# A change to a kernel

A Trainium2 kernel in Tile for eight cores. Each change is traced through the code before it is run; then its result is given, and at the end why.

## The inputs

From the reference program:

~~~python
D_MODEL = 1024
BATCH = 1
SEQ = 256
DEPTH = 1
D_MIX = D_MODEL
MOBA_HEADS = 8
MOBA_HEAD_DIM = 64
MOBA_WIDTH = MOBA_HEADS * MOBA_HEAD_DIM
MOBA_BLOCK = 256
MOBA_TOPK = 3
MOBA_QCHUNK = 128
ROPE_THETA = 500000.0
ROPE_DIM = MOBA_HEAD_DIM // 4
DN_HEADS = 4
DN_KEY_DIM = 128
DN_VAL_DIM = 128
DN_QK_WIDTH = DN_HEADS * DN_KEY_DIM
DN_WIDTH = DN_HEADS * DN_VAL_DIM
DN_CONV = 4
DN_CONV_CH = 2 * DN_QK_WIDTH + DN_WIDTH
DN_CHUNK = 64
IN_SPLITS = (MOBA_WIDTH, MOBA_WIDTH, MOBA_WIDTH, MOBA_WIDTH,
             DN_QK_WIDTH, DN_QK_WIDTH, DN_WIDTH, DN_WIDTH, DN_HEADS, DN_HEADS)
D_IN = sum(IN_SPLITS)
NORM_EPS = 1e-6
NEG_INF = -1e30
kernel_name = "hymba_moba_gated_deltanet_layer"
_drawn_inputs = setup_float32
def setup_float32(seed: int = 0) -> dict:
    key = jax.random.key(0)
    ks = jax.random.split(key, 12)
    f32 = jnp.float32
    nrm = lambda k_, shape: jax.random.normal(k_, shape, f32)
    x = nrm(ks[0], (BATCH, SEQ, D_MODEL))
    c = nrm(ks[1], (BATCH, D_MODEL))
    ada_w = nrm(ks[2], (DEPTH, D_MODEL, 3 * D_MODEL)) * (0.5 * D_MODEL ** -0.5)
    ada_b = 0.01 * nrm(ks[3], (DEPTH, 3 * D_MODEL))
    pre_norm_w = 1.0 + 0.02 * nrm(ks[4], (DEPTH, D_MODEL))
    post_norm_w = 1.0 + 0.02 * nrm(ks[5], (DEPTH, D_MODEL))
    w_in = nrm(ks[6], (DEPTH, D_MODEL, D_IN)) * D_MODEL ** -0.5
    conv_w = nrm(ks[7], (DEPTH, DN_CONV, DN_CONV_CH)) * DN_CONV ** -0.5
    a_log = jnp.log(jax.random.uniform(ks[8], (DEPTH, DN_HEADS), f32, 1.0, 16.0))
    dt = jnp.exp(jax.random.uniform(ks[9], (DEPTH, DN_HEADS), f32, math.log(0.001), math.log(0.1)))
    dt_bias = dt + jnp.log(-jnp.expm1(-dt))
    dn_norm_w = 1.0 + 0.02 * nrm(ks[10], (DEPTH, DN_VAL_DIM))
    w_out = nrm(ks[11], (DEPTH, D_MIX, D_MODEL)) * D_MIX ** -0.5
    return {"x": x, "c": c, "ada_w": ada_w, "ada_b": ada_b, "pre_norm_w": pre_norm_w,
            "post_norm_w": post_norm_w, "w_in": w_in, "conv_w": conv_w, "a_log": a_log,
            "dt_bias": dt_bias, "dn_norm_w": dn_norm_w, "w_out": w_out}
def setup_float32(seed=0):
    import zlib
    import numpy as np
    out = dict(_drawn_inputs(seed))
    spreads = {}
    factors = {'ada_b': 4.716, 'pre_norm_w': 6.122, 'post_norm_w': 22.603, 'dn_norm_w': 27.97}
    for name, (base, spread) in spreads.items():
        noise = np.random.default_rng([zlib.crc32(name.encode()), seed]).standard_normal(out[name].shape)
        drawn = base * np.exp(spread * noise) if base else spread * noise
        out[name] = __import__('jax').numpy.asarray(drawn.astype(out[name].dtype))
    for name, factor in factors.items():
        out[name] = (out[name] * factor).astype(out[name].dtype)
    return out
def setup_inputs():
    return {k: jnp.asarray(v).astype(jnp.bfloat16) for k, v in setup_float32(0).items()}
~~~

## The kernel

This version passes the check below.

~~~python
import numpy as np
import ml_dtypes
import concourse.bass as bass
from concourse import mybir
BF = mybir.dt.bfloat16
F32 = mybir.dt.float32
ACT = mybir.ActivationFunctionType
OP = mybir.AluOpType
AX = mybir.AxisListType
GROUPS = [list(range(8))]
NEG = -1e30
def input_shard_spec():
    eight = ("core_a", "core_b", "hbm")
    return {"c": (None, eight), "ada_w": (None, eight, None)}
def _consts():
    i = np.arange(128)
    r, c = i[:, None], i[None, :]
    ident = np.eye(128)
    upper = (r <= c).astype(np.float64)
    same = (r // 16) == (c // 16)
    bd = same.astype(np.float64)
    m_in = (same & (r > c)).astype(np.float64)
    m_int = (same & (r < c)).astype(np.float64)
    m_off = (~same & (r > c)).astype(np.float64)
    m_caus = np.where(r >= c, 0.0, NEG)
    i16 = ((i[:, None] % 16) == np.arange(16)[None, :]).astype(np.float64)
    perm = np.zeros((128, 128))
    for base in (0, 64):
        for a in range(8):
            perm[base + a + 8, base + a] = 1.0
            perm[base + a, base + a + 8] = 1.0
    blk = ((r % 32) == (c % 32)).astype(np.float64)
    t = np.arange(256, dtype=np.float64)
    inv = np.power(500000.0, -np.arange(0, 16, 2, dtype=np.float64) / 16.0)
    ang = t[None, :] * inv[:, None]
    cos = np.ones((128, 256))
    sin = np.zeros((128, 256))
    for base in (0, 64):
        cos[base : base + 8] = np.cos(ang)
        cos[base + 8 : base + 16] = np.cos(ang)
        sin[base : base + 8] = -np.sin(ang)
        sin[base + 8 : base + 16] = np.sin(ang)
    a = np.concatenate([upper, 1.0 - upper, -upper, m_in, m_int, m_off, bd, i16], axis=1)
    b = np.concatenate([m_caus, perm, blk, cos, sin], axis=1)
    f = lambda z: z.astype(ml_dtypes.bfloat16)
    return f(ident), f(a), f(b)
def kernel(tc, ins, outs):
    nc = tc.nc
    out = outs[0]
    ci, ca, cbm = _consts()
    ci_d = nc.inline_tensor(ci, name="ci")
    ca_d = nc.inline_tensor(ca, name="ca")
    cb_d = nc.inline_tensor(cbm, name="cbm")
    PE, DVE, SC, GP = nc.tensor, nc.vector, nc.scalar, nc.gpsimd
    ld = nc.sync.dma_start
    with tc.sbuf_pool(name="sb", bufs=1) as sb, tc.psum_pool(name="ps", bufs=1) as psp, tc.manual_schedule():
        bk = [psp.tile([128, 512], F32, name=f"bank{i}") for i in range(8)]
        def st(shape, dt=BF, name=None):
            return sb.tile(list(shape), dt, name=name)
        def mm(o, l, r, a=True, z=True, **kw):
            PE.matmul(o, lhsT=l, rhs=r, start=a, stop=z, **kw)
        wz = st([128, 512], name="wz")
        DVE.memset(wz[:], 0.0)
        def warm(b, n):
            for _ in range(n):
                mm(b[:], wz[:, 0:128], wz[:])
        def coll(out_t):
            h = tc.collective(replica_groups=GROUPS, shared_outs=[out_t], sems=1)
            return h, h.__enter__()
        ada = st([128, 3072], name="ada")
        ld(out=ada[:, 0:1024], in_=ins["ada_w"][0, :, 0:1024])
        c_sb = st([128, 1], name="c_sb")
        SC.dma_start(out=c_sb[:], in_=ins["c"][0, :].rearrange("(p o) -> p o", o=1))
        ld(out=ada[:, 1024:2048], in_=ins["ada_w"][0, :, 1024:2048])
        SC.preload_act_table_set("natural_log_exp_and_others")
        x_sb = st([128, 2, 1024], name="x_sb")
        xr = ins["x"][0, :, :].rearrange("(t p) d -> p t d", p=128)
        ld(out=x_sb[:, 0, :], in_=xr[:, 0, :])
        ld(out=x_sb[:, 1, :], in_=xr[:, 1, :])
        Ic = st([128, 128], name="Ic")
        ld(out=Ic[:], in_=ci_d[:, :])
        I = Ic[:]
        rows = st([44, 128], name="rows")
        ld(out=rows[12:36, :], in_=ins["ada_b"][0, :].rearrange("(m p) -> m p", p=128))
        ld(out=rows[36:44, :], in_=ins["pre_norm_w"][0, :].rearrange("(m p) -> m p", p=128))
        pid = nc.sync.partition_id()
        par = pid % 2
        hd = pid // 2
        h128 = hd * 128
        wr = ins["w_in"][0, :, :].rearrange("(c p) n -> p c n", p=128)
        wg = st([128, 8, 5], name="wg")
        A = st([128, 912], name="A")
        Bc = st([128, 896], name="Bc")
        w1 = st([128, 8, 384], name="w1")
        w2 = st([128, 8, 128], name="w2")
        w3 = st([128, 8, 192], name="w3")
        wo = st([128, 8, 1024], name="wo")
        xg = st([128, 256], name="xg")
        mhalf = st([128, 2], F32, name="mhalf")
        GP.memset(mhalf[:], -0.5)
        phalf = st([128, 2], F32, name="phalf")
        GP.memset(phalf[:], 0.5)
        epsx = st([128, 1], F32, name="epsx")
        GP.memset(epsx[:], 1e-6)
        one1 = st([128, 1], name="one1")
        GP.memset(one1[:], 1.0)
        ONE1 = one1[:]
        mq = st([128, 256], name="mq")
        mk = st([128, 256], name="mk")
        GP.memset(mq[64:128, :], 0.0)
        GP.memset(mk[64:128, :], 0.0)
        pad = st([128, 3, 259], name="pad")
        GP.memset(pad[:, :, 0:3], 0.0)
        mall = st([128, 8, 16], F32, name="mall")
        h1, cc1 = coll(mall[:])
        gpid = GP.partition_id()
        ghd = gpid // 2
        gh128 = ghd * 128
        dpar = DVE.partition_id() % 2
        cw3 = ins["conv_w"][0, :, :].rearrange("t (g n) -> t g n", g=3)
        GP.dma_start(out=rows[0:12, :], in_=cw3[:, :, bass.ds(gh128, 128)])
        adt = st([128, 2], name="adt")
        GP.dma_start(out=adt[:, 0:1], in_=ins["a_log"][:, bass.ds(ghd, 1)].to_broadcast([128, 1]))
        GP.dma_start(out=adt[:, 1:2], in_=ins["dt_bias"][:, bass.ds(ghd, 1)].to_broadcast([128, 1]))
        UPP, LOW, NUPP = A[:, 0:128], A[:, 128:256], A[:, 256:384]
        M_IN, M_INT, M_OFF, BD = A[:, 384:512], A[:, 512:640], A[:, 640:768], A[:, 768:896]
        I16 = A[:, 896:912]
        M_CAUS, PERM, BLK = Bc[:, 0:128], Bc[:, 128:256], Bc[:, 256:384]
        COS, SIN = Bc[:, 384:640], Bc[:, 640:896]
        ec = st([128, 1], F32, name="ec")
        SC.activation(ec[:], c_sb[:], ACT.Exp, scale=-1.0)
        DVE.tensor_scalar(ec[:], ec[:], 1.0, None, OP.add)
        DVE.reciprocal(ec[:], ec[:])
        scb = st([128, 1], name="scb")
        DVE.tensor_tensor(scb[:], ec[:], c_sb[:], OP.mult)
        pmod = bk[4]
        warm(bk[7], 7)
        for m in range(16):
            mm(pmod[:, m : m + 1], ada[:, 128 * m : 128 * m + 128], scb[:])
        mpart = st([128, 16], F32, name="mpart")
        hold = DVE.tensor_copy(mpart[:], pmod[:, 0:16])
        ssx = st([128, 2], F32, name="ssx")
        junk = st([128, 1024], F32, name="junk")
        junk2 = st([128, 1024], F32, name="junk2")
        rsx = st([128, 2], F32, name="rsx")
        lnx = st([128, 2], F32, name="lnx")
        dgx = st([128, 2, 128], name="dgx")
        def xln(t):
            SC.activation(lnx[:, t : t + 1], ssx[:, t : t + 1], ACT.Ln, scale=1.0 / 1024, bias=bx[:, t : t + 1])
            SC.activation(rsx[:, t : t + 1], lnx[:, t : t + 1], ACT.Exp, scale=-0.5)
        def xmm(t):
            for c in range(8):
                o = 256 * (c % 2) + 128 * t
                mm(bk[c // 2][:, o : o + 128], x_sb[:, t, 128 * c : 128 * c + 128], dgx[:, t, :])
        warm(bk[7], 6)
        inc = cc1.remote_dma_broadcast_einops(mall[:], mpart[:], remote_sem=cc1.sems[0], repeat="R p f -> S p R f")
        first = ld(out=wg[:], in_=wr[:, :, bass.ds(hd + 4096, 5)])
        tc.add_manual_dep(
            first.ins, hold.ins.name,
            mybir.DependencyInfo(mybir.DependencyClass.Sync, mybir.DependencyReason.DATA), reason="order",
        )
        ld(out=w1[:, 0:4, 0:128], in_=wr[:, 0:4, bass.ds(h128 + 2560, 128)])
        ld(out=w1[:, 4:8, 0:128], in_=wr[:, 4:8, bass.ds(h128 + 2560, 128)])
        ld(out=w1[:, :, 256:384], in_=wr[:, :, bass.ds(h128 + 3072, 128)])
        ld(out=A[:, 0:384], in_=ca_d[:, 0:384])
        ld(out=A[:, 384:912], in_=ca_d[:, 384:912])
        ld(out=w2[:, :, 0:64], in_=wr[:, :, bass.ds(pid * 64, 64)])
        ld(out=w2[:, :, 64:128], in_=wr[:, :, bass.ds(pid * 64 + 512, 64)])
        ld(out=Bc[:], in_=cb_d[:, :])
        ld(out=w1[:, :, 128:256], in_=wr[:, :, bass.ds(h128 + 2048, 128)])
        ld(out=w3[:, :, 0:64], in_=wr[:, :, bass.ds(pid * 64 + 1024, 64)])
        ld(out=w3[:, :, 64:128], in_=wr[:, :, bass.ds(pid * 64 + 1536, 64)])
        ld(out=w3[:, :, 128:192], in_=wr[:, :, bass.ds(pid * 64 + 3584, 64)])
        dnw = st([128, 1], name="dnw")
        ld(out=dnw[64:128, :], in_=ins["dn_norm_w"][0, bass.ds(par * 64, 64)].rearrange("(p o) -> p o", o=1))
        ld(out=ada[:, 2048:3072], in_=ins["ada_w"][0, :, 2048:3072])
        wsrc = ins["w_out"][0, :, :].rearrange("(s r p) n -> s p r n", s=2, p=64)
        ld(out=wo[0:64, :, :], in_=wsrc[0])
        for g in range(4):
            ld(out=xg[32 * g : 32 * g + 32, :], in_=ins["x"][0, bass.ds(pid * 32, 32), 256 * g : 256 * g + 256])
        pnw = st([128, 256], name="pnw")
        for g in range(4):
            ld(
                out=pnw[32 * g : 32 * g + 32, :],
                in_=ins["post_norm_w"][:, 256 * g : 256 * g + 256].to_broadcast([32, 256]),
            )
        cc1.wait_inc(cc1.sems[0], inc, acquire=[mall[:]])
        h1.__exit__(None, None, None)
        msum = st([128, 16], F32, name="msum")
        bx = st([128, 2], F32, name="bx")
        cut = [576, 560]
        rms = lambda t: SC.activation(
            junk[:, 0 : cut[t]], x_sb[:, t, 0 : cut[t]], ACT.Square, accum_out=ssx[:, t : t + 1]
        )
        def rms2(t):
            z = x_sb[:, t, cut[t] : 1024]
            DVE.scalar_tensor_tensor(
                junk2[:, cut[t] : 1024], z, 1.0, z, OP.mult, OP.mult, accum_out=bx[:, t : t + 1]
            )
            DVE.tensor_scalar(bx[:, t : t + 1], bx[:, t : t + 1], 1.0 / 1024, 1e-6, OP.mult, OP.add)
        rms(0)
        rms2(0)
        GP.tensor_scalar(rsx[:, 0:1], ssx[:, 0:1], 1.0 / 1024, bx[:, 0:1], OP.mult, OP.add)
        GP.tensor_tensor(rsx[:, 0:1], rsx[:, 0:1], mhalf[:, 0:1], OP.pow)
        rms(1)
        rms2(1)
        xln(1)
        DVE.tensor_scalar(dgx[:, 0, :], I, rsx[:, 0:1], None, OP.mult)
        prow = bk[4][:, 64:108]
        mm(prow, rows[:], I[0:44, 0:44])
        pc = st([128, 44], F32, name="pc")
        DVE.tensor_copy(pc[:], prow)
        DVE.tensor_reduce(msum[:], mall[:].rearrange("p r f -> p f r"), AX.X, OP.add)
        DVE.tensor_scalar(dgx[:, 1, :], I, rsx[:, 1:2], None, OP.mult)
        DVE.tensor_tensor(msum[:], msum[:], pc[:, 12:28], OP.add)
        xmm(0)
        xmm(1)
        DVE.scalar_tensor_tensor(msum[:, 8:16], msum[:, 8:16], 1.0, pc[:, 36:44], OP.add, OP.mult)
        ea = st([128, 1], F32, name="ea")
        SC.activation(ea[:], adt[:, 0:1], ACT.Exp)
        dtf = st([128, 1], F32, name="dtf")
        GP.tensor_copy(dtf[:], adt[:, 1:2])
        dgw = st([128, 12, 128], name="dgw")
        def tap(j):
            GP.tensor_scalar(dgw[:, j, :], I, pc[:, j : j + 1], None, OP.mult)
        for g3 in (1, 2):
            for t in range(4):
                tap(3 * t + g3)
        tap(0)
        tap(3)
        hT = st([128, 8, 256], name="hT")
        pg = bk[5]
        pk, pv, pq = bk[6][:, 0:256], bk[7][:, 0:256], bk[7][:, 256:512]
        order = [0, 2, 1, 3, 4, 6, 5, 7]
        for n, c in enumerate(order):
            src = bk[c // 2][:, 256 * (c % 2) : 256 * (c % 2) + 256]
            sc, sh = msum[:, 8 + c : 9 + c], msum[:, c : c + 1]
            if n % 2 == 0:
                DVE.tensor_scalar(hT[:, c, :], src, sc, sh, OP.mult, OP.add)
            else:
                SC.activation(hT[:, c, :], src, ACT.Identity, scale=sc, bias=sh)
            for t in range(2):
                mm(
                    pg[:, 8 * t : 8 * t + 5], hT[:, c, 128 * t : 128 * t + 128], wg[:, c, :],
                    n == 0 and t == 0, n == 7 and t == 1,
                )
            mm(pk, w1[:, c, 0:128], hT[:, c, :], n == 0, n == 7)
        def proj_f(p, w, lo, c0=0, c1=8):
            for c in range(c0, c1):
                mm(p, w[:, c, lo : lo + 128], hT[:, c, :], c == 0, c == 7)
        def conv(o, j, t0=0, t1=4):
            for t in range(t0, t1):
                mm(o, dgw[:, 3 * t + [2, 1, 0][j], :], pad[:, j, t : t + 256], t == 0, t == 3)
        ck, cv, cq = bk[4][:, 0:256], bk[6][:, 0:256], bk[7][:, 256:512]
        pgv = pg[:, 0:16].rearrange("p (t f) -> p t f", t=2)
        au = st([128, 2], F32, name="au")
        u = st([128, 2], F32, name="u")
        beta = st([128, 2], F32, name="beta")
        SC.activation(au[:], pgv[:, :, 4], ACT.Abs, bias=dtf[:])
        SC.activation(u[:], pgv[:, :, 4], ACT.Identity, bias=dtf[:])
        SC.activation(au[:], au[:], ACT.Exp, scale=-1.0)
        SC.activation(beta[:], pgv[:, :, 0], ACT.Exp, scale=-1.0)
        SC.activation(au[:], au[:], ACT.Ln, bias=1.0)
        SC.preload_act_table_set("exp_and_others")
        DVE.tensor_copy(pad[:, 1, 3:259], pk)
        proj_f(pv, w1, 256, 0, 4)
        conv(ck, 1)
        proj_f(pv, w1, 256, 4, 5)
        g = st([128, 2], F32, name="g")
        gh = st([128, 2], name="gh")
        gl = st([128, 2], name="gl")
        DVE.tensor_scalar(u[:], u[:], 0.0, ea[:], OP.max, OP.mult)
        DVE.scalar_tensor_tensor(g[:], au[:], ea[:], u[:], OP.mult, OP.add)
        DVE.scalar_tensor_tensor(gh[:], au[:], ea[:], u[:], OP.mult, OP.add)
        DVE.tensor_tensor(gl[:], g[:], gh[:], OP.subtract)
        DVE.tensor_scalar(beta[:], beta[:], 1.0, None, OP.add)
        DVE.reciprocal(beta[:], beta[:])
        wide = lambda z: z.to_broadcast([128, 128])
        pX = bk[1]
        for b in range(2):
            o = pX[:, 128 * b : 128 * b + 128]
            for i, gg in enumerate((gh, gl)):
                mm(o, wide(gg[:, b : b + 1]), UPP, i == 0, False)
                mm(o, NUPP, wide(gg[:, b : b + 1]), False, i == 1)
        proj_f(pv, w1, 256, 5, 8)
        pm = bk[5][:, 256:512]
        proj_f(pm, w2, 0, 0, 3)
        th = [st([128, 256], F32, name=f"th{j}") for j in range(3)]
        act = st([128, 3, 256], name="act")
        vT, kT, qT = act[:, 0, :], act[:, 1, :], act[:, 2, :]
        aX = st([128, 256], F32, name="aX")
        SC.activation(th[1][:], ck, ACT.Tanh, scale=0.5)
        SC.activation(aX[:], pX[:, 0:256], ACT.Abs)
        DVE.scalar_tensor_tensor(kT, th[1][:], 1.0, ck, OP.add, OP.mult)
        E = st([128, 2, 128], name="E")
        fl = lambda z: z.rearrange("p a b -> p (a b)")
        SC.activation(fl(E[:]), aX[:], ACT.Exp, scale=-1.0)
        SC.copy(pad[:, 0, 3:259], pv)
        pA = bk[2]
        k0, k1 = kT[:, 0:128], kT[:, 128:256]
        mm(pA[:, 0:128], k0, k0)
        mm(pA[:, 128:256], k1, k1)
        mm(pA[:, 256:384], k1, k0)
        ksq = st([128, 256], name="ksq")
        DVE.tensor_tensor(ksq[:], kT, kT, OP.mult)
        pS = bk[3][:, 64:66]
        for t in range(2):
            mm(pS[:, t : t + 1], ksq[:, 128 * t : 128 * t + 128], ONE1)
        pR, pT, pC = bk[0][:, 0:128], bk[0][:, 128:256], bk[0][:, 384:386]
        for i, gg in enumerate((gh, gl)):
            mm(pR, wide(gg[:, 0:1]), LOW, i == 0, i == 1)
        for i, gg in enumerate((gh, gl)):
            mm(pT, wide(gg[:, 1:2]), UPP, i == 0, i == 1)
        for i, gg in enumerate((gh, gl)):
            mm(pC[:, 0:1], UPP, gg[:, 1:2], i == 0, i == 1)
        for i, gg in enumerate((gh, gl)):
            mm(pC[:, 1:2], LOW, gg[:, 0:1], i == 0, i == 1)
        proj_f(pm, w2, 0, 3, 6)
        bc2 = lambda m: m.unsqueeze(1).to_broadcast([128, 2, 128])
        DIN = st([128, 2, 128], name="DIN")
        DOFF = st([128, 2, 128], name="DOFF")
        DVE.tensor_tensor(DIN[:], E[:], bc2(M_IN), OP.mult)
        sk = st([128, 2], F32, name="sk")
        K = st([128, 2, 128], name="K1")
        T = st([128, 2, 128], name="T1")
        ss = st([128, 2], F32, name="ss")
        pAd = pA[:, 0:256].rearrange("p (a b) -> p a b", a=2)
        DVE.tensor_scalar(sk[:], pS, 4e-6, None, OP.add)
        DVE.tensor_tensor(K[:], pAd, DIN[:], OP.mult)
        DVE.reciprocal(ss[:], sk[:])
        DVE.scalar_tensor_tensor(ss[:], ss[:], -1.0, beta[:], OP.mult, OP.mult)
        cb = st([128, 2], F32, name="cb")
        SC.activation(cb[:], pC, ACT.Copy, scale=-1.0)
        s_ = lambda b: ss[:, b : b + 1]
        sbc = ss[:].unsqueeze(2).to_broadcast([128, 2, 128])
        bT, bK, bR, bY = bk[1], bk[4], bk[3], bk[2]
        def scaled(T):
            DVE.tensor_tensor(T[:], bT[:, 0:256].rearrange("p (a b) -> p a b", a=2), sbc, OP.mult)
        for b in range(2):
            mm(bT[:, 128 * b : 128 * b + 128], K[:, b, :], I)
        scaled(T)
        DVE.tensor_tensor(DOFF[:], E[:], bc2(M_OFF), OP.mult)
        KO = st([128, 2, 128], name="KO")
        DVE.tensor_tensor(KO[:], pAd, DOFF[:], OP.mult)
        proj_f(pm, w2, 0, 6, 8)
        proj_f(pq, w1, 128, 0, 3)
        tap(6)
        tap(9)
        bs = st([128, 2], F32, name="bs")
        GP.tensor_scalar(bs[:], sk[:], 0.25, None, OP.mult)
        GP.tensor_tensor(bs[:], bs[:], phalf[:], OP.pow)
        DX = st([128, 256], name="DX")
        SC.activation(DX[:, 0:128], pR, ACT.Exp, scale=-1.0, bias=cb[:, 0:1])
        SC.activation(DX[:, 128:256], pT, ACT.Exp, scale=-1.0, bias=cb[:, 1:2])
        qk = st([128, 256], name="qk")
        SC.copy(qk[:], pm)
        qc = st([128, 256], name="qc")
        rt = st([128, 256], name="rt")
        qp = st([128, 256], name="qp")
        GP.tensor_tensor(qc[:], qk[:], COS, OP.mult)
        DTm = st([128, 3, 128], name="DTm")
        def tk_mm(T, K, wantT=True):
            if wantT:
                for b in range(2):
                    mm(bT[:, 128 * b : 128 * b + 128], K[:, b, :], T[:, b, :])
            for b in range(2):
                mm(bK[:, 128 * b : 128 * b + 128], T[:, b, :], K[:, b, :])
        def tk_ev(i):
            K = st([128, 2, 128], name=f"K{i}")
            T = st([128, 2, 128], name=f"T{i}")
            SC.copy(fl(K[:]), bK[:, 0:256])
            scaled(T)
            return T, K
        def rt_mm(K, RT):
            for b in range(2):
                mm(bR[:, 16 * b : 16 * b + 16], K[:, b, :], RT(b))
        def rt_ev(RT, nm):
            r = st([128, 2, 16], name=nm)
            for b in range(2):
                DVE.scalar_tensor_tensor(r[:, b, :], bR[:, 16 * b : 16 * b + 16], s_(b), RT(b), OP.mult, OP.add)
            return r
        ptm = bk[0][:, 0:384]
        def proj_t(t, c0=0, c1=8):
            for c in range(c0, c1):
                mm(ptm[:, 192 * t : 192 * t + 192], hT[:, c, 128 * t : 128 * t + 128], w3[:, c, :], c == 0, c == 7)
        tk_mm(T, K)
        rt_mm(K, lambda b: I16)
        conv(cv, 0, 0, 2)
        prm = bk[5][:, 0:256]
        mm(prm, PERM, qk[:])
        conv(cv, 0, 2, 4)
        T2, K2 = tk_ev(2)
        RT1 = rt_ev(lambda b: I16, "RT1")
        SC.copy(qp[:], prm)
        GP.tensor_tensor(rt[:], qp[:], SIN, OP.mult)
        SC.activation(th[0][:], cv, ACT.Tanh, scale=0.5)
        GP.tensor_tensor(mq[0:64, :], qc[0:64, :], rt[0:64, :], OP.add)
        GP.tensor_tensor(mk[0:64, :], qc[64:128, :], rt[64:128, :], OP.add)
        GP.tensor_tensor(DTm[:, 0::2, :], E[:], bc2(UPP), OP.mult)
        GP.tensor_copy(DTm[:, 1, :], DX[:, 128:256])
        dnc = st([128, 1], F32, name="dnc")
        GP.memset(dnc[0:64, :], 0.5)
        GP.tensor_scalar(dnc[64:128, :], dnw[64:128, :], -0.5 * 128**0.5, None, OP.mult)
        cf32 = st([128, 256], F32, name="cf32")
        GP.tensor_copy(cf32[:, 0:128], I)
        GP.tensor_copy(cf32[:, 128:256], BLK)
        IF, BLKF = cf32[:, 0:128], cf32[:, 128:256]
        tk_mm(T2, K2)
        rt_mm(K2, lambda b: RT1[:, b, :])
        proj_f(pq, w1, 128, 3, 7)
        T4, K4 = tk_ev(4)
        RT2 = rt_ev(lambda b: RT1[:, b, :], "RT2")
        DVE.scalar_tensor_tensor(vT, th[0][:], 1.0, cv, OP.add, OP.mult)
        tk_mm(T4, K4, False)
        rt_mm(K4, lambda b: RT2[:, b, :])
        proj_f(pq, w1, 128, 7, 8)
        proj_t(0, 0, 2)
        pV = bk[6][:, 0:256]
        for t in range(2):
            mm(pV[:, 128 * t : 128 * t + 128], vT[:, 128 * t : 128 * t + 128], I)
        K8 = st([128, 2, 128], name="K8")
        SC.copy(fl(K8[:]), bK[:, 0:256])
        RT4 = rt_ev(lambda b: RT2[:, b, :], "RT4")
        SC.copy(pad[:, 2, 3:259], pq)
        BKt = st([128, 3, 128], name="BKt")
        DVE.tensor_tensor(BKt[:, 2, :], pA[:, 256:384], DX[:, 0:128], OP.mult)
        rt_mm(K8, lambda b: RT4[:, b, :])
        gall = st([128, 8, 8], F32, name="gall")
        h2, cc2 = coll(gall[:])
        pgt = bk[2][:, 480:488]
        for m in range(8):
            mm(pgt[:, m : m + 1], ada[:, 2048 + 128 * m : 2048 + 128 * m + 128], scb[:])
        conv(cq, 2, 0, 2)
        sp = bk[5]
        for t in range(2):
            lo, n = 128 * t, 128 * (t + 1)
            mm(sp[:, lo : lo + n], mq[:, 128 * t : 128 * t + 128], mk[:, 0:n], True, False)
            mm(sp[:, lo + n - 128 : lo + n], I, M_CAUS, False, True)
        RT8 = rt_ev(lambda b: RT4[:, b, :], "RT8")
        MT = st([128, 2, 128], name="MT")
        for b in range(2):
            DVE.tensor_tensor(
                MT[:, b, :].rearrange("p (a j) -> p a j", j=16),
                RT8[:, b, :].unsqueeze(1).to_broadcast([128, 8, 16]),
                BD.rearrange("p (a j) -> p a j", j=16),
                OP.mult,
            )
        gpart = st([128, 8], F32, name="gpart")
        hold2 = DVE.tensor_copy(gpart[:], pgt)
        inc = cc2.remote_dma_broadcast_einops(gall[:], gpart[:], remote_sem=cc2.sems[0], repeat="R p f -> S p R f")
        first = ld(out=wo[64:128, :, :], in_=wsrc[1])
        tc.add_manual_dep(
            first.ins, hold2.ins.name,
            mybir.DependencyInfo(mybir.DependencyClass.Sync, mybir.DependencyReason.DATA), reason="order",
        )
        for t in range(2):
            SC.activation(BKt[:, t, :], pV[:, 128 * t : 128 * t + 128], ACT.Copy, scale=bs[:, t : t + 1])
        cc2.wait_inc(cc2.sems[0], inc, acquire=[gall[:]])
        h2.__exit__(None, None, None)
        oall = st([128, 8, 32], name="oall")
        h3, cc3 = coll(oall[:])
        def y_mm(T, Y, add, add1=False):
            if add1:
                mm(bY[:, 0:256], I, Y[:, 128:384], True, False)
            mm(bY[:, 0:256], T[:, 1, :], Y[:, 128:384], not add1, True)
            if add:
                mm(bR[:, 0:128], I, Y[:, 0:128], True, False)
            mm(bR[:, 0:128], T[:, 0, :], Y[:, 0:128], not add, True)
        def n_mm(l, r):
            for b in range(2):
                mm(bT[:, 128 * b : 128 * b + 128], l[:, b, :], r[:, b, :])
        def nk_mm(l, r):
            for b in range(2):
                mm(bK[:, 128 * b : 128 * b + 128], l[:, b, :], r[:, b, :])
        def ev(i, wantK, Yp=None, extra=lambda: None):
            NT = st([128, 2, 128], name=f"NT{i}")
            Y = st([128, 384], name=f"Y{i}")
            NK = None
            if wantK:
                NK = st([128, 2, 128], name=f"NK{i}")
                SC.copy(fl(NK[:]), bK[:, 0:256])
            scaled(NT)
            extra()
            if Yp is None:
                SC.copy(Y[:, 128:384], bY[:, 0:256])
            SC.copy(Y[:, 0:128], bR[:, 0:128])
            if Yp is not None:
                DVE.tensor_tensor(Y[:, 128:384], bY[:, 0:256], Yp[:, 128:384], OP.add)
            return NT, NK, Y
        P = st([128, 384], name="P")
        mx = st([128, 2], F32, name="mx")
        sm = st([128, 2], F32, name="sm")
        n_mm(KO, MT)
        nk_mm(MT, KO)
        y_mm(MT, fl(BKt[:]), False)
        conv(cq, 2, 2, 4)
        proj_t(0, 2, 4)
        NT, NK, Y = ev(1, True)
        DVE.tensor_reduce(mx[:, 0:1], sp[:, 0:128], AX.X, OP.max)
        DVE.tensor_reduce(mx[:, 1:2], sp[:, 128:384], AX.X, OP.max)
        n_mm(NK, NT)
        nk_mm(NT, NK)
        y_mm(NT, Y, True)
        proj_t(0, 4, 7)
        def between():
            DVE.tensor_scalar(mx[:], mx[:], -0.125, None, OP.mult)
            SC.activation(th[2][:], cq, ACT.Tanh, scale=0.5)
        NT2, NK2, Y2 = ev(2, True, Y, between)
        DVE.scalar_tensor_tensor(qT, th[2][:], 1.0, cq, OP.add, OP.mult)
        qsq = st([128, 256], name="qsq")
        GP.tensor_tensor(qsq[:], qT, qT, OP.mult)
        for t in range(2):
            lo, n = 128 * t, 128 * (t + 1)
            SC.activation(
                P[:, lo : lo + n], sp[:, lo : lo + n], ACT.Exp, bias=mx[:, t : t + 1], scale=0.125,
                accum_out=sm[:, t : t + 1],
            )
        n_mm(NK2, NT2)
        y_mm(NT2, Y2, True, True)
        pP = bk[7][:, 0:384]
        mm(pP[:, 0:256], k0, qT)
        mm(pP[:, 256:384], k1, qT[:, 128:256])
        proj_t(0, 7, 8)
        proj_t(1, 0, 2)
        NT4, _, Y4 = ev(3, False)
        PT = st([128, 384], name="PT")
        PmT = st([128, 384], name="PmT")
        DVE.tensor_tensor(PT[:], pP, fl(DTm[:]), OP.mult)
        pS2 = bk[5][:, 0:2]
        for t in range(2):
            mm(pS2[:, t : t + 1], qsq[:, 128 * t : 128 * t + 128], ONE1)
        pZ = bT[:, 0:128]
        mm(pZ, Y4[:, 256:384], I, True, False)
        mm(pZ, Y4[:, 256:384], NT4[:, 1, :], False, True)
        mm(bR[:, 0:128], I, Y4[:, 0:128], True, False)
        mm(bR[:, 0:128], NT4[:, 0, :], Y4[:, 0:128], False, True)
        mm(bY[:, 0:128], I, Y4[:, 128:256], True, False)
        mm(bY[:, 0:128], NT4[:, 1, :], Y4[:, 128:256], False, False)
        U1 = st([128, 128], name="U1")
        Z = st([128, 128], name="Z")
        SC.copy(Z[:], pZ)
        eo = st([128, 2], F32, name="eo")
        DVE.tensor_scalar(eo[:], pS2, 4e-6, 1.6384e-2, OP.add, OP.mult)
        DVE.tensor_scalar(U1[:], bR[:, 0:128], s_(0), None, OP.mult)
        DVE.reciprocal(sm[:], sm[:])
        gsum = st([128, 8], F32, name="gsum")
        pgb = bk[7]
        gv = gsum[:].rearrange("p (g u) -> p u g", u=2)
        grep = st([128, 2, 4, 32], F32, name="grep")
        DVE.tensor_reduce(gsum[:], gall[:].rearrange("p r f -> p f r"), AX.X, OP.add)
        DVE.tensor_tensor(gsum[:], gsum[:], pc[:, 28:36], OP.add)
        pPT = bk[6]
        for j in range(3):
            mm(pPT[:, 128 * j : 128 * j + 128], P[:, 128 * j : 128 * j + 128], I)
        proj_t(1, 2, 4)
        SC.copy(PmT[:], pPT[:, 0:384])
        ptv = ptm.rearrange("p (t f) -> p t f", t=2)
        bU = bY
        po = [bk[4], bk[3]]
        mm(bU[:, 0:128], Z[:], U1[:], False, True)
        mm(po[0][:, 0:128], PT[:, 0:128], U1[:])
        mm(po[1][:, 0:128], PT[:, 128:256], U1[:], True, False)
        proj_t(1, 4, 8)
        U2 = st([128, 128], name="U2")
        DVE.tensor_scalar(U2[:], bU[:, 0:128], s_(1), None, OP.mult)
        mm(po[1][:, 0:128], PT[:, 256:384], U2[:], False, True)
        og = st([128, 2, 128], name="og")
        jk = st([128, 128], F32, name="jk")
        gz = st([128, 2, 128], name="gz")
        mvs = st([128, 2, 64], name="mvs")
        thg = st([128, 2, 128], F32, name="thg")
        fo = [st([128, 1], F32, name=f"fo{t}") for t in range(2)]
        def square(t):
            SC.activation(jk[:], po[t][:, 0:128], ACT.Square, accum_out=fo[t][:])
            GP.tensor_tensor(fo[t][:], fo[t][:], eo[:, t : t + 1], OP.add)
            GP.tensor_tensor(fo[t][:], fo[t][:], mhalf[:, 0:1], OP.pow)
        pom = bk[6]
        def ogm(t):
            for j in range(t + 1):
                mm(
                    pom[:, 64 * t : 64 * t + 64], PmT[:, 128 * (t + j) : 128 * (t + j) + 128], mvs[:, j, :],
                    j == 0, j == t,
                )
        def ogm2(t):
            DVE.scalar_tensor_tensor(
                og[:, t, 0:64], pom[:, 64 * t : 64 * t + 64], sm[:, t : t + 1], gz[:, t, 0:64], OP.mult, OP.mult
            )
        def ogz(t):
            DVE.scalar_tensor_tensor(
                og[:, t, 64:128], po[t][:, bass.ds(dpar * 64, 64)], fo[t][:], gz[:, t, 64:128], OP.mult, OP.mult
            )
        square(0)
        SC.activation(thg[:], ptv[:, :, 64:192], ACT.Tanh, scale=0.5)
        square(1)
        SC.copy(mvs[:], ptv[:, :, 0:64])
        for uu in range(2):
            GP.tensor_copy(grep[:, uu, :, :], gv[:, uu, :].unsqueeze(2).to_broadcast([128, 4, 32]))
        ogm(0)
        ogm(1)
        warm(bk[1], 2)
        DVE.scalar_tensor_tensor(gz[:], thg[:], 1.0, ptv[:, :, 64:192], OP.add, OP.mult)
        ogm2(0)
        ogm2(1)
        ogz(0)
        ogz(1)
        pOT = [bk[2], bk[0]]
        payload = st([128, 8, 32], name="payload")
        for t in range(2):
            mm(pOT[t][:, 0:128], og[:, t, :], I)
        pay = payload[:].rearrange("p a b -> p (a b)")
        SC.activation(pay[:, 0:128], pOT[0][:, 0:128], ACT.Copy, scale=dnc[:])
        DVE.tensor_scalar(pay[:, 128:256], pOT[1][:, 0:128], dnc[:], None, OP.mult)
        SC.preload_act_table_set("natural_log_exp_and_others")
        for uu in range(2):
            mm(pgb[:, 128 * uu : 128 * uu + 128], grep[:, uu, :, :].rearrange("p a b -> p (a b)"), IF)
        warm(bk[1], 3)
        inc = cc3.remote_dma_broadcast_einops(oall[:], payload[:], remote_sem=cc3.sems[0], rearrange="R p S f -> S p R f")
        cc3.wait_inc(cc3.sems[0], inc, acquire=[oall[:]])
        h3.__exit__(None, None, None)
        fall = st([128, 8, 256], name="fall")
        h4 = tc.collective(replica_groups=GROUPS, shared_outs=[fall[:]], sems=4)
        cc4 = h4.__enter__()
        gp = st([128, 256], F32, name="gp")
        DVE.tensor_tensor(gp[:], pgb[:, 0:256], pnw[:], OP.mult)
        py = bk[4]
        for r in range(8):
            for g4 in range(4):
                mm(
                    py[32 * g4 : 32 * g4 + 32, 0:256], oall[:, r, :], wo[:, r, 256 * g4 : 256 * g4 + 256],
                    r == 0, r == 7, tile_position=(0, 32 * g4),
                )
        ysq = st([128, 1], F32, name="ysq")
        jy = st([128, 256], F32, name="jy")
        SC.activation(jy[:], py[:, 0:256], ACT.Square, accum_out=ysq[:])
        pys = bk[3]
        mm(pys[:, 0:1], BLKF, ysq[:])
        ry = st([128, 1], F32, name="ry")
        SC.activation(ry[:], pys[:, 0:1], ACT.Ln, scale=1.0 / 1024, bias=epsx[:])
        SC.activation(ry[:], ry[:], ACT.Exp, scale=-0.5)
        yg = st([128, 256], F32, name="yg")
        DVE.tensor_tensor(yg[:], py[:, 0:256], gp[:], OP.mult)
        fin = st([128, 256], name="fin")
        od = out[0, :, :].rearrange("(r t) n -> t r n", t=32)
        DVE.scalar_tensor_tensor(fin[:], yg[:], ry[:], xg[:], OP.mult, OP.add)
        quarters = [slice(32 * g, 32 * g + 32) for g in range(4)]
        incs = [
            cc4.remote_dma_broadcast_einops(fall[q], fin[q, :], remote_sem=cc4.sems[g], repeat="R p f -> S p R f")
            for g, q in enumerate(quarters)
        ]
        for g, q in enumerate(quarters):
            cc4.wait_inc(cc4.sems[g], incs[g], acquire=[fall[q]])
            nc.sync.dma_start(out=od[:, :, 256 * g : 256 * g + 256], in_=fall[q, :, :])
        h4.__exit__(None, None, None)
~~~

## The check

Each version is built for the chip and then run in the instruction-level simulator with its race detector on. The run must end, and the outputs must be finite and agree with the reference within bounds. A version can fail by a data race, a semaphore race, a deadlock, NaN or inf, wrong values, a read of memory that it has not written, or a refusal by the build. The simulator fills memory that was never written with NaN and refuses most reads of bytes that still belong to an earlier tile. Tile gives a tile its slot at its first write; tiles of one tag take their slots in the order in which the code first writes them, while other ready work may be reordered; a deadlock over slots is found when the kernel is built. The race detector takes semaphore waits and drains, with what follows from them, as order. Queue order serves between TensorE's matmuls and transposes, except in the row-tile case below; on another engine it does not order a compute instruction's write after an earlier compute instruction's read, whatever the distance. It also counts as data races, when nothing orders them, two engines on one PSUM bank and 32-partition quadrant, reads included; two matmuls from different row tiles of one tiling mode into one bank and quadrant; and two Pool instructions in which different Q7 cores both read or both write the same 16 partitions, the cores being counted from each operand's start partition. A wait on an engine's compute instruction covers its earlier compute instructions. Most reads of SBUF or PSUM bytes last written under another tensor's name are refused, padding included.

## Change 1, to the kernel above

~~~diff
--- before.py
+++ after.py
@@ -498,23 +498,17 @@
         NT, NK, Y = ev(1, True)
         DVE.tensor_reduce(mx[:, 0:1], sp[:, 0:128], AX.X, OP.max)
         DVE.tensor_reduce(mx[:, 1:2], sp[:, 128:384], AX.X, OP.max)
+        SC.activation(th[2][:], cq, ACT.Tanh, scale=0.5)
         n_mm(NK, NT)
         nk_mm(NT, NK)
         y_mm(NT, Y, True)
         proj_t(0, 4, 7)
         def between():
             DVE.tensor_scalar(mx[:], mx[:], -0.125, None, OP.mult)
-            SC.activation(th[2][:], cq, ACT.Tanh, scale=0.5)
         NT2, NK2, Y2 = ev(2, True, Y, between)
         DVE.scalar_tensor_tensor(qT, th[2][:], 1.0, cq, OP.add, OP.mult)
         qsq = st([128, 256], name="qsq")
         GP.tensor_tensor(qsq[:], qT, qT, OP.mult)
-        for t in range(2):
-            lo, n = 128 * t, 128 * (t + 1)
-            SC.activation(
-                P[:, lo : lo + n], sp[:, lo : lo + n], ACT.Exp, bias=mx[:, t : t + 1], scale=0.125,
-                accum_out=sm[:, t : t + 1],
-            )
         n_mm(NK2, NT2)
         y_mm(NT2, Y2, True, True)
         pP = bk[7][:, 0:384]
@@ -539,6 +533,12 @@
         U1 = st([128, 128], name="U1")
         Z = st([128, 128], name="Z")
         SC.copy(Z[:], pZ)
+        for t in range(2):
+            lo, n = 128 * t, 128 * (t + 1)
+            SC.activation(
+                P[:, lo : lo + n], sp[:, lo : lo + n], ACT.Exp, bias=mx[:, t : t + 1], scale=0.125,
+                accum_out=sm[:, t : t + 1],
+            )
         eo = st([128, 2], F32, name="eo")
         DVE.tensor_scalar(eo[:], pS2, 4e-6, 1.6384e-2, OP.add, OP.mult)
         DVE.tensor_scalar(U1[:], bR[:, 0:128], s_(0), None, OP.mult)
@@ -549,18 +549,17 @@
         grep = st([128, 2, 4, 32], F32, name="grep")
         DVE.tensor_reduce(gsum[:], gall[:].rearrange("p r f -> p f r"), AX.X, OP.add)
         DVE.tensor_tensor(gsum[:], gsum[:], pc[:, 28:36], OP.add)
-        pPT = bk[6]
-        for j in range(3):
-            mm(pPT[:, 128 * j : 128 * j + 128], P[:, 128 * j : 128 * j + 128], I)
-        proj_t(1, 2, 4)
-        SC.copy(PmT[:], pPT[:, 0:384])
+        proj_t(1, 2, 5)
         ptv = ptm.rearrange("p (t f) -> p t f", t=2)
         bU = bY
         po = [bk[4], bk[3]]
         mm(bU[:, 0:128], Z[:], U1[:], False, True)
         mm(po[0][:, 0:128], PT[:, 0:128], U1[:])
         mm(po[1][:, 0:128], PT[:, 128:256], U1[:], True, False)
-        proj_t(1, 4, 8)
+        proj_t(1, 5, 8)
+        pPT = bk[6]
+        for j in range(3):
+            mm(pPT[:, 128 * j : 128 * j + 128], P[:, 128 * j : 128 * j + 128], I)
         U2 = st([128, 128], name="U2")
         DVE.tensor_scalar(U2[:], bU[:, 0:128], s_(1), None, OP.mult)
         mm(po[1][:, 0:128], PT[:, 256:384], U2[:], False, True)
@@ -593,6 +592,7 @@
         SC.activation(thg[:], ptv[:, :, 64:192], ACT.Tanh, scale=0.5)
         square(1)
         SC.copy(mvs[:], ptv[:, :, 0:64])
+        SC.copy(PmT[:], pPT[:, 0:384])
         for uu in range(2):
             GP.tensor_copy(grep[:, uu, :, :], gv[:, uu, :].unsqueeze(2).to_broadcast([128, 4, 32]))
         ogm(0)
~~~

### Trace

1. Hunks.
 - (a) `SC.activation(th[2][:], cq, ACT.Tanh, scale=0.5)` leaves `between()` and goes ahead of `n_mm(NK, NT)`. It reads bank 7 cols 256:512 and writes `th[2]`.
 - (b) The loop of two Exps (reads `sp` = bank 5 and `mx`, writes `P` and `sm`) moves from before `n_mm(NK2, NT2)` to after `SC.copy(Z[:], pZ)`.
 - (c) The three `pPT` matmuls (bank 6, cols 0:384) move behind the projections. The split `proj_t(1, 2, 4)`/`(1, 4, 8)` becomes `(1, 2, 5)`/`(1, 5, 8)` in bank 0.
 - (d) `SC.copy(PmT[:], pPT[:, 0:384])` moves to after the `mvs` copy.

2. Hunk (a): is `cq` complete? `conv(cq, 2, 0, 2)` and `conv(cq, 2, 2, 4)` both precede, the latter with `stop` at t=3. The next bank-7 writer, `mm(pP[:, 0:256], k0, qT)`, comes after `qT`, which reads `th[2]` and `cq`. Closed: the reader sits between the last conv and `pP`. `between()` still scales `mx` by -0.125 before either Exp.

3. Hunk (c), counts: c runs 0,1 then 2,3,4 then 5,6,7. Start at c=0 and stop at c=7 are unchanged, eight terms in bank 0 cols 192:384. The other matmuls placed between go to banks 2, 4, 3 and 6, so no `start` clears bank 0's bits mid-group. Closed.

4. Hunks (c) and (d): bank 6. `pV` was read by the BKt activations long before. `pPT` writes 0:128, 128:256 and 256:384, each a finished group. `PmT` reads all of it ahead of `ogm(0)`, which writes `pom` = bank 6 cols 0:64 and itself reads `PmT`. The `ogm` writes therefore follow the copy. Closed by the place of `SC.copy(PmT...)` before `ogm(0)`.

5. Waiting: could ScalarE and TensorE block each other? Exp needs `mx` (DVE, earlier) and bank 5; `pPT` needs `P`; `PmT` needs `pPT`. `square(0)` needs `po[0]`, issued before `pPT`; `square(1)` needs `U2`, which needs `bU`. `DVE.reciprocal(sm[:], sm[:])` still follows the Exps in the code. All edges point backwards in program order, so no cycle appears.

6. Hunk (b): who writes bank 5 between the old and new places of the Exp? `sp = bk[5]`, and scores of query tile 0 occupy cols 0:128. Between the two places stands `pS2 = bk[5][:, 0:2]`, with `mm(pS2[:, t : t + 1], qsq[:, 128 * t : 128 * t + 128], ONE1)` for t=0 and 1. `mm` defaults to start=True, so each overwrites its column: col 0 gets the sums of squares of queries 0..127, col 1 those of queries 128..255. Before the change the Exp had already consumed cols 0 and 1. Now the t=0 Exp reads `sp[:, 0:128]` after both writes.

7. Does a wait rescue it? Tile orders accesses as the code writes them: `pS2` write, then Exp read on bank 5. This is ordered, so it is no race, but the values read are `pS2`. `qsq` depends only on `qT`, so nothing holds these matmuls back behind the Exp. Cols 128:384 for t=1 are intact.

8. Wrong finite values, or overflow? `pre_norm_w` is multiplied by 6.122, so `hT` has a spread near 6. `w_in` has spread 1/32 over 1024 terms, so projected q is near 6; four taps of spread 0.5 keep it near 6. `qT` is (1+tanh(c/2))·c, about 2c for positive c and small for negative: mean square about 0.5·4·36 = 72. Over 128 partitions the sum is about 9000.

9. The Exp computes exp(0.125·value + mx), with `mx` = -0.125 × the true row maximum. The replaced entry gives about 1100. Attention scores are about 36·8 = 288 in spread, or 36 after 0.125, so a row bias is around minus one hundred at most. The exponent stays in the hundreds or above, far beyond the fp32 limit near 88.7. `P[:, 0:2]` and `sm[:, 0:1]` become inf on practically every row, including rows where the causal mask had put about -1e30 in col 1.

10. Onward: the reciprocal makes `sm` 0. `mm(pPT..., P..., I)` multiplies inf by the identity's zeros, giving NaN, which reaches `PmT`, `pom`, `og` and the output. The Trainium skill's PSUM page fits step 6: a `first_mm` write overwrites its elements directly.

11. Steps 2 to 5 close; step 6 is certain on every schedule that respects the written order. The forecast is a failure by inf in `P` and `sm` at the moved Exp, then NaN. Finite wrong values would need the overflow in step 9 not to happen, which the input scales make unlikely.

Verdict before the run: it produces NaN or inf (chance of passing: 3 in 100).

### Result

The version produced NaN or inf.

~~~text
concourse.bass_interp.WorkerFailure: Worker process crashed during simulation: 1 (exit code 1), 2 (exit code 1), 3 (exit code 1), 5 (exit code 1), 6 (exit code 1), 8 (exit code 1)
Worker 1 raised bass_rust.NonfiniteError: dt.float32@bank5_107_set:[[512, 128], [1, 128]]_acted has 256 nonfinite elements, 1.5625%
(The other workers' errors are in this exception's `raised`, and on stderr.)
~~~

## Trying a fix

Step 6 already names this fault. The message's 256 nonfinite elements in the [128, 128] view of `bank5_107_set` are 1.5625% of 16384, exactly two columns on 128 partitions: the two `pS2` columns that the moved t=0 Exp reads as scores and turns into inf.

~~~diff
--- before.py
+++ after.py
@@ -521,5 +521,5 @@
         PmT = st([128, 384], name="PmT")
         DVE.tensor_tensor(PT[:], pP, fl(DTm[:]), OP.mult)
-        pS2 = bk[5][:, 0:2]
+        pS2 = bk[5][:, 384:386]
         for t in range(2):
             mm(pS2[:, t : t + 1], qsq[:, 128 * t : 128 * t + 128], ONE1)
~~~

The scores fill columns 0:384 of bank 5, and `pm`, the last user of 384:512, was copied into `qk` long before. `start` clears only bits, and both score groups are finished, so their data stays for the Exps. The `pS2` matmuls, the Exps and the `eo` read share the bank across engines, but Tile orders those accesses in code order and no cycle arises. The other moves keep their dependencies, so a hidden second fault is unlikely. Chance of passing: 93 in 100.

The patched version passed the check.

The passing run confirms that overlapping columns were the only fault the check found; the patched version was not run on a chip. The patch cures it: the real scores reach the t=0 Exp, and no part of the change is given up. The `pS2` matmuls and the `eo` read still share bank 5 with the Exps and are ordered with them. By the code, placing the Exps just ahead of those matmuls would also serve, at the cost of part of the delay (not run). No hunk was tested alone.

## Why change 1 failed

The deciding rule is from the code, with the PSUM page's statement that a `first_mm` write overwrites: each matmul with the default `start=True` replaces its own columns, whatever stood there. Tile keeps the written order, so this is no race. In the passing kernel both Exps stood ahead of the `pS2` matmuls, so the scores were consumed first. On a chip the same ordered matmuls would overwrite those scores, so attention would be corrupted there too (not run).

The trace in hindsight. Step 6 decided it, and steps 8 and 9 turned wrong values into overflow. Their estimate, about 72 times 128 or 9216, then about 1100 in the exponent, agrees with the failed run and with the patched version, in which the same Exps stay finite once the columns are apart.

Step 3 is false in "go to banks 2, 4, 3 and 6": between `proj_t(1, 2, 5)` and `proj_t(1, 5, 8)` only banks 2, 4 and 3 are written, and bank 6 follows the latter. Earlier in the same group, after `proj_t(1, 0, 2)`, banks 5, 1, 3 and 2 are written. Its conclusion stands, since bank 0 is in neither list.

Step 9 is false in "rows where the causal mask": in columns 0 and 1 the mask hits row 0 alone, in column 1.

The NaN of step 10 is not run, since the simulation stopped at the Exp.

To carry over. When a read of a PSUM bank is moved later, list every write, by any engine, into the same columns between the old and new places. A `start=True` matmul or a copy there replaces the data, and an accumulating matmul may add to it, in proper order and with no race to report.
